# A change to a kernel

A Trainium2 kernel in raw Bass for eight cores. Each change is traced through the code before it is run; then its result is given, and at the end why.

## The inputs

From the reference program:

~~~python
D_MODEL = 1024
BATCH = 1
SEQ = 512
DEPTH = 1
MLA_HEADS = 8
MLA_Q_LORA = 256
MLA_KV_LORA = 128
MLA_NOPE = 64
MLA_ROPE = 32
MLA_V = 64
Q_BLOCK = 128
ROPE_THETA = 10000.0
SWA_HEADS = 8
SWA_KV_HEADS = 2
SWA_HD = 64
WINDOW = 128
BLOCK = 128
REL_BUCKETS = 32
REL_MAX_DIST = 128
MEM_LEN = 256
MEM_HEADS = 4
MEM_HD = 128
N_BRANCH = 3
D_FF = 4 * D_MODEL
EPS = 1e-6
IN_SIZES = (
    MLA_Q_LORA,
    MLA_KV_LORA + MLA_ROPE,
    SWA_HEADS * SWA_HD,
    SWA_KV_HEADS * SWA_HD,
    SWA_KV_HEADS * SWA_HD,
    MEM_HEADS * MEM_HD,
    N_BRANCH * D_MODEL,
)
IN_COLS = sum(IN_SIZES)
kernel_name = "hybrid_mla_swa_mem_gated_block"
_drawn_inputs = setup_inputs
def setup_inputs(seed: int = 0) -> dict:
    key = jax.random.key(seed)
    ks = jax.random.split(key, 24)
    def nrm(k, shape, scale):
        return jax.random.normal(k, shape, jnp.float32) * scale
    def gain(k, shape):
        return 1.0 + 0.02 * jax.random.normal(k, shape, jnp.float32)
    L, D = DEPTH, D_MODEL
    return {
        "x": nrm(ks[0], (BATCH, SEQ, D), 1.0),
        "mem": nrm(ks[1], (BATCH, MEM_LEN, D), 1.0),
        "rel_bias": nrm(ks[2], (REL_BUCKETS, SWA_HEADS), 0.5),
        "attn_norm": gain(ks[3], (L, D)),
        "mem_norm": gain(ks[4], (L, D)),
        "w_in": nrm(ks[5], (L, D, IN_COLS), D ** -0.5),
        "b_gate": nrm(ks[6], (L, N_BRANCH * D), 0.02),
        "mla_q_norm": gain(ks[7], (L, MLA_Q_LORA)),
        "w_uq": nrm(ks[8], (L, MLA_Q_LORA, MLA_HEADS * (MLA_NOPE + MLA_ROPE)), MLA_Q_LORA ** -0.5),
        "mla_kv_norm": gain(ks[9], (L, MLA_KV_LORA)),
        "w_ukv": nrm(ks[10], (L, MLA_KV_LORA, MLA_HEADS * (MLA_NOPE + MLA_V)), MLA_KV_LORA ** -0.5),
        "attn_sinks": nrm(ks[11], (L, SWA_HEADS), 0.5),
        "w_mem_kv": nrm(ks[12], (L, D, 2 * MEM_HEADS * MEM_HD), D ** -0.5),
        "w_o_mla": nrm(ks[13], (L, MLA_HEADS * MLA_V, D), (MLA_HEADS * MLA_V) ** -0.5),
        "w_o_swa": nrm(ks[14], (L, SWA_HEADS * SWA_HD, D), (SWA_HEADS * SWA_HD) ** -0.5),
        "w_o_mem": nrm(ks[15], (L, MEM_HEADS * MEM_HD, D), (MEM_HEADS * MEM_HD) ** -0.5),
        "w_out": nrm(ks[16], (L, D, D), D ** -0.5),
        "mlp_norm": gain(ks[17], (L, D)),
        "w_up": nrm(ks[18], (L, D, D_FF), D ** -0.5),
        "w_down": nrm(ks[19], (L, D_FF, D), D_FF ** -0.5),
        "final_norm": gain(ks[20], (D,)),
    }
def setup_inputs(seed=0):
    import zlib
    import numpy as np
    out = dict(_drawn_inputs(seed))
    spreads = {}
    factors = {'attn_norm': 8.0,
     'mem_norm': 8.0,
     'b_gate': 8.0,
     'mla_q_norm': 8.0,
     'mla_kv_norm': 8.0,
     'attn_sinks': 169.847,
     'mlp_norm': 9.898,
     'final_norm': 25.964}
    for name, (base, spread) in spreads.items():
        noise = np.random.default_rng([zlib.crc32(name.encode()), seed]).standard_normal(out[name].shape)
        drawn = base * np.exp(spread * noise) if base else spread * noise
        out[name] = __import__('jax').numpy.asarray(drawn.astype(out[name].dtype))
    for name, factor in factors.items():
        out[name] = (out[name] * factor).astype(out[name].dtype)
    return out
~~~

## The kernel

This version passes the check below. Parts that the changes do not touch are left out, as marked.

~~~python
from contextlib import ExitStack
import numpy as np
import concourse.bass as bass
from concourse import mybir
F32 = mybir.dt.float32
F32R = mybir.dt.float32r
ALU = mybir.AluOpType
ACT = mybir.ActivationFunctionType
AX_X = mybir.AxisListType.X
P = 128
CORES = 8
D, S, M, FF = 1024, 512, 256, 4096
TOK = S // CORES
KD = D // P
HALF = D // 2
EPS = 1e-6
NEG = -(2.0 ** 100)
HM, DM = 4, 128
HS, DS, GS = 8, 64, 2
RS = HS // GS
HA, NOPE, ROPE, DV = 8, 64, 32, 64
QL, KVL = 256, 128
BUCKETS, WINDOW = 32, 128
KT = S // P
KW = 3 * TOK
OWN = 2 * TOK
DIST = 256
COL_KV = QL
COL_QS = COL_KV + KVL + ROPE
COL_KS = COL_QS + HS * DS
COL_VS = COL_KS + GS * DS
COL_QM = COL_VS + GS * DS
COL_G = COL_QM + HM * DM
NKV = KVL + ROPE + 2 * GS * DS
MLA, SWA, MEM = range(3)
PANEL = 4 * D
SLOTS = 7
SPLIT = 3
HPANEL = PANEL // 2
PANELS = (["w_mk", "w_mv", "w_kv", "w_cq", ("w_q", 0), ("w_q", 1)]
# ... lines 41 to 46 left out
PANEL_AT = {name: n for n, name in enumerate(PANELS)}
MLP0 = PANEL_AT[("w_up", 0)]
WIDTH = {"w_cq": KD * QL}
KV_HALF = KD // 2 * NKV
PACED = len(PANELS) - 7
def slot(n):
    return n if n < 2 else (2, 3, 4, 5, 0, 1, 6)[(n - 2) % SLOTS]
def before(n):
    return [slot(m) for m in range(n)].count(slot(n))
WHOLE = slice(0, HALF)
LAST_COLS = [slice(0, 256), slice(256, HALF)]
PIECES = [[(0, 2 * D, [(0, WHOLE), (1, WHOLE)]), (2 * D, 4 * D, [(2, WHOLE), (3, WHOLE)])],
          [(k * D, k * D + D, [(k, WHOLE)]) for k in range(3)]
          + [(3 * D + HALF * n, 3 * D + HALF * n + HALF, [(3, cols)]) for n, cols in enumerate(LAST_COLS)]]
C_ID, C_TRI, C_KCOS, C_KSIN, C_QCOS, C_QSIN, C_PARTS, C_HALVES, C_END = np.cumsum(
    [0, P, TOK, KT * 16, KT * 16, 16, 16, 3, 2]).tolist()
GM = 32
G_ATTN, G_MEM, G_Q, G_KV, G_MLP, G_END = np.cumsum([0, KD, KD, 2, 1, KD]).tolist()
U_QN, U_QR, U_UK, U_UV, U_END = np.cumsum(
    [0, 2 * HA * NOPE, 2 * HA * ROPE, HA // 2 * KVL, HA * DV]).tolist()
def hybrid_layer(nc, a):
    with ExitStack() as ctx:
        place = [-(-nc.sbuf_base // 32) * 32]
        def sb(name, width, at=None, dt=F32):
            off = place[0] if at is None else at
            if at is None:
                place[0] += -(-4 * width // 32) * 32
                assert place[0] <= nc.sbuf_usable_end, (name, place[0])
            return nc.alloc_sbuf_tensor_at(name, [P, width], dt, offset=off)[:, :], off
        def sem(name):
            return ctx.enter_context(nc.semaphore(name))
        ring, ring_at = sb("ring", SLOTS * PANEL)
        x_at, sq_at = ring_at + 4 * (SLOTS - 1) * PANEL, ring_at + 4 * (SLOTS - 2) * PANEL
        xT = sb("xT", KD * S, x_at)[0].rearrange("p (k n) -> p k n", k=KD)
        sq_x = sb("sq_x", KD * S, sq_at)[0].rearrange("p (k n) -> p k n", k=KD)
        sq_m = sb("sq_m", KD * M, sq_at - 4 * PANEL)[0].rearrange("p (k n) -> p k n", k=KD)
        rows_sb, _ = sb("rows_sb", DIST)
        gm, gm_at = sb("gm", GM + KD * M)
        gains, mT_at = gm[:, 0:G_END], gm_at + 4 * GM
        mT = gm[:, GM:].rearrange("p (k n) -> p k n", k=KD)
        x_lo = sb("x_lo", KD * S, x_at, F32R)[0].rearrange("p (k n) -> p k n", k=KD)
        m_lo = sb("m_lo", KD * M, ring_at + 4 * (3 * PANEL + KD * QL), F32R)[0].rearrange("p (k n) -> p k n", k=KD)
        w_lo = [sb(f"w_lo{n}", HPANEL, ring_at + 4 * HPANEL * n, F32R)[0] for n in range(2 * SPLIT)]
# ... lines 90 to 93 left out
        late = [early_at]
        def over(name, width, dt=F32):
            off = late[0]
            late[0] += -(-4 * width // 32) * 32
            return sb(name, width, off, dt)[0], off
        tab, _ = sb("tab", C_END)
        rel, _ = sb("rel", HS)
        hot, _ = sb("hot", DIST)
        mla_mask, _ = sb("mla_mask", S)
        pair, _ = sb("pair", P)
        seen, _ = sb("seen", S, early_at)
        sinks, _ = sb("sinks", RS)
        w_mla, _ = sb("w_mla", U_END)
        vec, vec_at = sb("vec", HALF)
        vec_parts, _ = sb("vec_parts", HALF, vec_at, F32R)
        vec_hi, _ = sb("vec_hi", HALF, mT_at, F32R)
        by_half, _ = sb("by_half", P, None, F32R)
        ones, _ = sb("ones", P)
        neg_half, _ = sb("neg_half", 1)
        km_flat, km_at = sb("kmT", HM * M)
        kmT = km_flat.rearrange("p (h n) -> p h n", h=HM)
        vm_flat, _ = sb("vm", 2 * HM * DM)
        vm = vm_flat.rearrange("p (t n) -> p t n", t=2)
        rep_m, _ = sb("rep_m", M)
        own = sb("own", KD * TOK)[0].rearrange("p (k n) -> p k n", k=KD)
        x_own, _ = sb("x_own", HALF)
        kvs = sb("kvs", 2 * 2 * GS * DS)[0].rearrange("p (t n) -> p t n", t=2)
        ckv = sb("ckv", KT * KVL)[0].rearrange("p (t n) -> p t n", t=KT)
        kr = sb("kr", KT * ROPE)[0].rearrange("p (t f n) -> p t f n", t=KT, f=2)
        ckvT_hi, ckvT_at = sb("ckvT_hi", S, None, F32R)
        kpeT, kpeT_at = sb("kpeT", S, None, F32R)
        ckvT_lo, _ = sb("ckvT_lo", S, mT_at, F32R)
        kpe_hi, _ = sb("kpe_hi", S, mT_at + 4 * HALF, F32R)
        qpe_hi, _ = sb("qpe_hi", HA * TOK, mT_at + 4 * HALF * 2, F32R)
        qpeT = sb("qpeT", HA * TOK, mT_at + 4 * HALF * 3, F32R)[0].rearrange("p (j n) -> p j n", j=4)
        bias = sb("bias", RS * KW)[0].rearrange("p (r n) -> p r n", r=RS)
        qsm, merge_at = over("qsm", HALF)
        cq, _ = over("cq", P)
        cqT = over("cqT", 2 * TOK)[0].rearrange("p (k n) -> p k n", k=2)
        qmT = over("qmT", 2 * P)[0].rearrange("p (i n) -> p i n", i=2)
        qsT = over("qsT", RS * P)[0].rearrange("p (r n) -> p r n", r=RS)
        ksT = over("ksT", GS * KW)[0].rearrange("p (g n) -> p g n", g=GS)
# ... lines 136 to 138 left out
        p_swa = over("p_swa", RS * KW)[0].rearrange("p (r n) -> p r n", r=RS)
# ... lines 140 to 158 left out
        y, _ = over("y", HALF)
# ... lines 160 to 165 left out
        x1, _ = sb("x1", HALF, kpeT_at)
        fgain, _ = sb("fgain", HALF, p_mla_at + 4 * HALF)
        out_sb, _ = sb("out_sb", HALF, p_mla_at + 4 * HALF * 2)
        junk, _ = sb("junk", HALF, p_mla_at + 4 * HALF * 3)
        junk_kv, _ = sb("junk_kv", P)
# ... lines 171 to 177 left out
        later = tab[:, C_TRI:C_TRI + TOK]
        def both(table, n, width):
            return table.rearrange("p (t n) -> p t n", n=16).unsqueeze(2).broadcast_to([width, n, 2, 16])
        def slot_of(name):
            n = slot(PANEL_AT[name])
            return ring[:, n * PANEL:(n + 1) * PANEL]
        ps = ctx.enter_context(nc.psum_tensor("ps", [P, 8 * 512], F32))
        def bank(n, lo=0, hi=512):
            return ps[:, 512 * n + lo:512 * n + hi]
        skew = nc.dram_tensor("skew", [HS, DIST], F32)
        slot_in = [sem(f"slot_in{n}") for n in range(SLOTS)]
        half_in = [sem(f"half_in{n}") for n in range(SLOTS)]
        last_in = [[sem(f"last_in{n}_{k}") for k in range(len(PIECES[n]))] for n in range(2)]
        panel_used, half_used, whi_done, wlo_done = sem("panel_used"), sem("half_used"), sem("whi_done"), sem("wlo_done")
        mhi_done, mlo_done, xhi_done, xlo_done = sem("mhi_done"), sem("mlo_done"), sem("xhi_done"), sem("xlo_done")
        rowhi_done, rowlo_done, vec_in, half_set = sem("rowhi_done"), sem("rowlo_done"), sem("vec_in"), sem("half_set")
        kpehi_done, qpehi_done, half_ready = sem("kpehi_done"), sem("qpehi_done"), sem("half_ready")
        ckvhi_done, qahi_done = sem("ckvhi_done"), sem("qahi_done")
        rep_done, own_step, own_turned, own_kept = sem("rep_done"), sem("own_step"), sem("own_turned"), sem("own_kept")
        seen_ready, mask_step, pair_done = sem("seen_ready"), sem("mask_step"), sem("pair_done")
        half_q_ready = sem("half_q_ready")
        mem_in, x_in = [sem("mem_in0"), sem("mem_in1")], [sem("x_in0"), sem("x_in1")]
        tab_in, quarter_in, rel_in, late_in = sem("tab_in"), sem("quarter_in"), sem("rel_in"), sem("late_in")
        ones_set = sem("ones_set")
        rows_ready, rows_copied, rows_out, bias_in, bias_done = (
            sem("rows_ready"), sem("rows_copied"), sem("rows_out"), sem("bias_in"), sem("bias_done"))
        mrs_spread, xrs_spread = sem("mrs_spread"), sem("xrs_spread")
        msq_done, madd_done, mss_ready, mrs_step = (
            sem("msq_done"), sem("madd_done"), sem("mss_ready"), sem("mrs_step"))
        xsq_done, xadd_done, xss_ready, xrs_step = (
            sem("xsq_done"), sem("xadd_done"), sem("xss_ready"), sem("xrs_step"))
        km_copied, vm_copied = sem("km_copied"), sem("vm_copied")
# ... lines 210 to 242 left out
        def arrived(n):
            return slot_in[slot(n)], 16 * (before(n) + (slot(n) >= SPLIT))
        def arrived_too(n):
            return half_in[slot(n)], 16 * ([slot(m) for m in range(MLP0, n + 1)].count(slot(n)) + (slot(n) < 2 * SPLIT))
        def whole(name):
            return panel_used, PANEL_AT[name] + 1
        block = ctx.enter_context(nc.Block())
        @block.sync
        def _(sp):
            def load_half(n):
                src = a["w_mk_second"] if n == 1 else a[PANELS[n // 2]][n % 2]
                sp.dma_start(ring[:, HPANEL * n:HPANEL * n + src.shape[-1]], src).then_inc(half_in[n], 16)
            def landed_for(n, piece):
                if n == len(PANELS) - 2:
                    return (arrived_too(n - 2), arrived(n - 1))[piece]
                return (arrived_too(n - 2), (last_in[0][0], 16), (last_in[0][0], 16), (last_in[0][1], 16), (last_in[0][1], 16))[piece]
            def load(n, half_after=None):
                name = PANELS[n]
                if before(n):
                    sp.wait_ge(panel_used, max(m for m in range(n) if slot(m) == slot(n)) + 1)
                src = a[name] if isinstance(name, str) else a[name[0]][name[1]]
                width = WIDTH.get(name, PANEL) if n < MLP0 else PANEL // 2
                sp.dma_start(slot_of(name)[:, 0:width], src if n < MLP0 else src[0]).then_inc(slot_in[slot(n)], 16)
                if half_after:
                    sp.wait_ge(*half_after)
                if n >= MLP0:
                    sp.dma_start(slot_of(name)[:, width:], src[1]).then_inc(half_in[slot(n)], 16)
# ... lines 270 to 272 left out
            for j, landed in enumerate((half_in[0], quarter_in)):
                at = slice(HPANEL // 2 * j, HPANEL // 2 * j + HPANEL // 2)
                sp.dma_start(ring[:, at], a["w_mk_first"][j]).then_inc(landed, 16)
            load_half(1)
            load_half(2)
            sp.dma_start(tab, a["tab"]).then_inc(tab_in, 16)
            load_half(3)
            for j in range(2):
                sp.dma_start(xT[:, 4 * j:4 * j + 4, :], a["xT"][j]).then_inc(x_in[j], 16)
            load_half(4)
            load_half(5)
            load(3)
            sp.dma_start(w_mla, a["w_mla"]).then_inc(late_in, 16)
            sp.wait_ge(ones_set, 2)
            for b in range(4):
                sp.dma_start(vec[32 * b:32 * b + 4, :], a["vec"][4 * b:4 * b + 4, :]).then_inc(vec_in, 16)
            sp.dma_start(sinks, a["sinks"]).then_inc(late_in, 16)
            sp.wait_ge(mss_ready, 1)
            load(4)
            sp.wait_ge(rows_out, 16)
            for g in range(GS):
                sp.dma_start(bias[TOK * g:TOK * g + TOK, :, :],
                             bass.AP(skew, RS * g * DIST, [[1, TOK], [DIST, RS], [1, KW]])).then_inc(bias_in, 16)
            load(6)
            sp.wait_ge(xss_ready, 1)
            load(5)
            load(7)
            sp.wait_ge(panel_used, SPLIT)
            for n in range(8, PACED):
                load(n)
            for n in range(PACED, len(PANELS) - 2):
                sp.wait_ge(*arrived_too(n - 2))
                load(n, arrived(n - 1))
            for n in (len(PANELS) - 2, len(PANELS) - 1):
                name = PANELS[n]
                sp.wait_ge(panel_used, n - SLOTS + 1)
                for piece, (lo, hi, parts) in enumerate(PIECES[n == len(PANELS) - 1]):
                    if n == len(PANELS) - 2:
                        src = a["w_down"][name[1]][piece]
                    else:
                        src = a["w_last"][piece] if parts[0][1] == WHOLE else a["w_last_cols"][LAST_COLS.index(parts[0][1])]
                    sp.wait_ge(*landed_for(n, piece))
                    sp.dma_start(slot_of(name)[:, lo:hi], src).then_inc(last_in[n - len(PANELS)][piece], 16)
            sp.wait_ge(out_ready, 1)
            sp.dma_start(a["out"][:, 0:HALF // 2], out_sb[:, 0:HALF // 2]).then_inc(out_done, 16)
            sp.wait_ge(out_done, 32)
        @block.gpsimd
        def _(pool):
            pool.memset(ones, 1.0).then_inc(ones_set, 1)
            pool.memset(vec, 0.0).then_inc(ones_set, 1)
            def rsqrt(buf, step):
                rows, n = buf.shape
                pool.wait_ge(half_ready, 1)
                pool.wait_ge(step, 1)
                pool.tensor_tensor(buf, buf, neg_half[0:rows, :].broadcast_to([rows, n]), ALU.pow).then_inc(step, 1)
            rsqrt(st["rs_m"], mrs_step)
            rsqrt(st["rs_x"], xrs_step)
            rsqrt(st["rs_kv"], kvrs_step)
            rsqrt(st["rs_q"], cqrs_step)
            rsqrt(st["rs1"], rs1_step)
            rsqrt(st["rs2"], rs2_step)
        @block.tensor
        def _(pe):
            def panel(name):
                pe.wait_ge(*arrived(PANEL_AT[name]))
                return slot_of(name)
            def dense(acc, name, act_of, first, last, ks=range(4)):
                w = panel(name).rearrange("p (k n) -> p k n", k=4)
                for k in ks:
                    if k == 2 and PANEL_AT[name] >= MLP0:
                        pe.wait_ge(*arrived_too(PANEL_AT[name]))
                    for half in range(2):
                        ins = pe.matmul(acc[TOK * half:TOK * half + TOK, :], act_of(k),
                                        w[:, k, HALF * half:HALF * half + HALF],
                                        start=first and k == 0, stop=last and k == 3)
                if 3 in ks:
                    ins.then_inc(panel_used, 1)
            def last_dense(acc, n, act_of):
                final = n == len(PANELS) - 1
                for piece, (lo, hi, parts) in enumerate(PIECES[final]):
                    pe.wait_ge(last_in[final][piece], 16)
                    w = slot_of(PANELS[n])[:, lo:hi].rearrange("p (k f n) -> p k f n", k=len(parts), f=2)
                    for at, (k, cols) in enumerate(parts):
                        for half in range(2):
                            ins = pe.matmul(acc[TOK * half:TOK * half + TOK, cols], act_of(k), w[:, at, half, :],
                                            start=False, stop=final and cols == LAST_COLS[-1])
                ins.then_inc(panel_used, 1)
            def mm3(dst, l_hi, l_lo, r_hi, r_lo, first, last):
                pe.matmul(dst, l_hi, r_hi, start=first, stop=False)
                pe.matmul(dst, l_lo, r_hi, start=False, stop=False)
                return pe.matmul(dst, l_hi, r_lo, start=False, stop=last)
            def split_half(n, k, blocks):
                width = HPANEL if n < 4 else KV_HALF
                if k % (blocks // 2) == 0:
                    pe.wait_ge(wlo_done, 2 * n + 1 + k // (blocks // 2))
                return [buf[:, 0:width].rearrange("p (k n) -> p k n", k=blocks)[:, k, :]
                        for buf in (w_hi[n % 2], w_lo[n])]
            def vector(acc, b, last):
                at = slice(32 * b, 32 * b + 4)
                return pe.matmul(acc, by_half[at, :], vec_parts[at, :], start=True, stop=last)
            def gate_half(b, j, n, ks=range(4)):
                if j == 0:
                    vector(bank(n), b, False)
                dense(bank(n), ("w_gate", 2 * b + j), lambda k: own[:, 4 * j + k, :], False, j == 1, ks)
            def square_sums(n, sq, tiles):
                for t in range(tiles):
                    last = pe.matmul(bank(n, 2 * t, 2 * t + 2), sq[:, 0, P * t:P * t + P], ones[:, 0:2], start=True, stop=True)
                return last
            def spread(dst, rstd, eye):
                return pe.matmul(dst, rstd.broadcast_to([rstd.shape[0], P]), eye, start=True, stop=True)
            pe.wait_ge(ones_set, 2)
            for _ in range(20):
                pe.matmul(bank(0, 0, P), ones, ones, start=True, stop=True)
            pe.wait_ge(rel_in, 48)
            pe.matmul(bank(7), ones[0:1, :], seen[0:1, :], start=True, stop=True).then_inc(seen_ready, 1)
            pe.matmul(bank(6, 0, DIST)[0:HS, :], rel[0:BUCKETS + 1, :], hot[0:BUCKETS + 1, :],
                      start=True, stop=True).then_inc(rows_ready, 1)
            for _ in range(20):
                pe.matmul(bank(0, 0, P), ones, ones, start=True, stop=True)
            for n in range(2):
                for i in range(2):
                    for k in range(KD):
                        if n == 0 and i == 0:
                            pe.wait_ge(mlo_done, k + 1)
                        w_h, w_l = split_half(n, k, KD) if i == 0 else [
# ... lines 398 to 404 left out
            for n in range(2, 4):
# ... lines 406 to 413 left out
                if n == 2:
                    pe.wait_ge(tab_in, 16)
                    pe.wait_ge(mrs_step, 2)
                    for t in range(2):
# ... lines 418 to 420 left out
            for k in range(KD):
                if k % 4 == 0:
                    pe.wait_ge(own_step, k // 4 + 1)
                half, c = divmod(k, 4)
                last = pe.transpose(bank(1 - half, P * c, P * c + P)[0:TOK, :], own[:, k, :], ident)
            last.then_inc(own_turned, 1)
            pe.wait_ge(rows_copied, 1)
            pe.wait_ge(mask_step, 1)
            for n in range(4, 2 * SPLIT):
                for t in range(KT):
                    width = NKV if t < 2 else KVL + ROPE
                    if n == 4 and t == 2:
                        pe.wait_ge(own_kept, 2)
                    if n == 5 and t == 0:
                        pe.wait_ge(km_copied, 2)
                        pe.wait_ge(xadd_done, 3)
                        square_sums(3, sq_x, KT).then_inc(xss_ready, 1)
                    if n == 5 and t == 2:
                        pe.wait_ge(xrs_step, 2)
# ... lines 440 to 543 left out
            SCORE_BANK = [2, 5, 0, 1]
            def mla_scores(j0):
                for j in (j0, j0 + 1):
                    q_hi, q_lo = [q[:, j, :, :].rearrange("p e n -> p (e n)") for q in (qaT_hi, qaT_lo)]
                    mm3(bank(SCORE_BANK[j]), q_hi, q_lo, ckvT_hi, ckvT_lo, True, False)
                    pe.matmul(bank(SCORE_BANK[j]), qpeT[:, j, :], kpeT, start=False, stop=True).then_inc(sa_ready, 1)
# ... lines 550 to 576 left out
            def window_out(g, e):
                return bank(7, 256 + P * g, 256 + P * g + P)[DS * e:DS * e + DS, :].rearrange("p (r n) -> p r n", r=2)
# ... lines 579 to 587 left out
            PT_BANK = [6, 3, 2, 7]
            def turn_mla(j):
                pe.wait_ge(pa_done, j + 1)
                for t in range(KT):
                    last = pe.transpose(bank(PT_BANK[j], P * t, P * t + P), p_mla[:, j, P * t:P * t + P], ident)
                last.then_inc(pta_ready, 1)
# ... lines 594 to 613 left out
            def turn(src, banks, cs, ready):
                for c in cs:
                    ins = pe.transpose(bank(banks[c // 2], P * (c % 2), P * (c % 2) + P), src[:, P * c:P * c + P], ident)
                ins.then_inc(ready, 1)
# ... lines 618 to 647 left out
            def turn_up(i):
                pe.wait_ge(relu_done, i + 1)
                if i >= 2:
                    pe.wait_ge(ut_done, i - 1)
                for c in range(4):
                    last = pe.transpose(bank(2 + i % 2, P * c, P * c + P), u[i % 2][:, P * c:P * c + P], ident)
                last.then_inc(ut_ready, 1)
            def down(i, j):
                pe.wait_ge(ut_done, i + 1)
                at = slice(TOK * j, TOK * j + TOK)
                if i < 3:
                    dense(bank(6), ("w_down", 2 * i + j), lambda k: uT[i][:, k, at], False, False)
                else:
                    last_dense(bank(6), len(PANELS) - 2 + j, lambda k: uT[i][:, k, at])
# ... lines 662 to 681 left out
        def _(act):
# ... lines 683 to 685 left out
            def split_w(n, pieces=(0, 1)):
                width = (HPANEL if n < 4 else KV_HALF) // 2
                act.wait_ge(half_in[n], 16)
                if n >= 2:
                    act.wait_ge([half_used, panel_used][n % 2], n // 2)
                for p in pieces:
                    if n == 0 and p == 1:
                        act.wait_ge(quarter_in, 16)
                    act.activation(w_hi[n % 2][:, width * p:width * p + width],
                                   ring[:, HPANEL * n + width * p:HPANEL * n + width * p + width],
                                   ACT.Copy).then_inc(whi_done, 1)
            act.wait_ge(ones_set, 1)
            act.activation(neg_half, ones[:, 0:1], ACT.Copy, scale=-0.5).then_inc(half_ready, 1)
            for j in range(2):
                act.wait_ge(mem_in[j], 16)
                for k in range(4 * j, 4 * j + 4):
                    act.activation(m_hi[:, k, :], mT[:, k, :], ACT.Copy,
                                   scale=gains[:, G_MEM + k:G_MEM + k + 1]).then_inc(mhi_done, 1)
                split_w(0, (j,))
            split_w(1)
            for j in range(2):
                act.activation(sq_m[:, 4 * j:4 * j + 4, :], mT[:, 4 * j:4 * j + 4, :], ACT.Square).then_inc(msq_done, 1)
            act.wait_ge(rows_ready, 1)
            act.activation(rows_sb[0:HS, :], bank(6, 0, DIST)[0:HS, :], ACT.Copy).then_inc(rows_copied, 1)
            act.wait_ge(rows_copied, 1)
            act.dma_start(skew.ap(), rows_sb[0:HS, :]).then_inc(rows_out, 16)
            split_w(2)
            split_w(3)
            def square_x(j):
                act.wait_ge(x_in[j // 2], 16)
                act.activation(sq_x[:, 2 * j:2 * j + 2, :], xT[:, 2 * j:2 * j + 2, :], ACT.Square).then_inc(xsq_done, 1)
            def raise_x(j):
                for k in range(4 * j, 4 * j + 4):
                    act.activation(x_hi[:, k, :], xT[:, k, :], ACT.Copy,
                                   scale=gains[:, G_ATTN + k:G_ATTN + k + 1]).then_inc(xhi_done, 1)
# ... lines 721 to 728 left out
            for half in range(2):
                act.activation(x_own[TOK * half:TOK * half + TOK, :], bank(1 - half)[0:TOK, :], ACT.Copy).then_inc(own_kept, 1)
            split_w(5)
            act.wait_ge(*whole("w_mv"))
# ... lines 733 to 737 left out
            KV_BANK = [6, 7, 0, 1]
# ... lines 739 to 756 left out
            def tanh(b, n):
                act.wait_ge(*whole(("w_gate", 2 * b + 1)))
                act.activation(gate[b], bank(n), ACT.Tanh, scale=0.5).then_inc(gate_done, 1)
# ... lines 760 to 786 left out
            def exp_mla(j):
                act.wait_ge(nega_done, j + 1)
                act.activation(p_mla[:, j, :], p_mla[:, j, :], ACT.Exp, bias=st["neg_a"][:, j:j + 1],
                               accum_out=st["sum_a"][:, j:j + 1]).then_inc(expa_done, 1)
# ... lines 791 to 802 left out
            PT_BANK = [6, 3, 2, 7]
# ... lines 804 to 829 left out
        def _(dve):
# ... lines 831 to 833 left out
            def mean(dst, src, width, step):
                dve.tensor_scalar(dst, src, 1.0 / width, EPS, ALU.mult, ALU.add).then_inc(step, 1)
            def bits(ap):
                return ap.bitcast(F32)
            def split_w(n, pieces=(0, 1)):
                width = (HPANEL if n < 4 else KV_HALF) // 2
                for p in pieces:
                    at = slice(width * p, width * p + width)
                    dve.wait_ge(whi_done, 2 * n + p + 1)
                    dve.tensor_tensor(w_lo[n][:, at], ring[:, HPANEL * n + width * p:HPANEL * n + width * p + width],
                                      bits(w_hi[n % 2][:, at]), ALU.subtract).then_inc(wlo_done, 1)
            def copy_km(j):
                dve.wait_ge(*(whole("w_mk") if j else (half_used, 1)))
                dve.tensor_tensor(kmT[:, 2 * j:2 * j + 2, :], bank(2 + j).rearrange("p (h n) -> p h n", h=2),
                                  rep_m.unsqueeze(1).broadcast_to([P, 2, M]), ALU.mult).then_inc(km_copied, 1)
            def fold(sq, step):
                for n, blocks in enumerate((4, 2, 1)):
                    if n:
                        dve.wait_ge(step, n)
                    dve.tensor_tensor(sq[:, 0:blocks, :], sq[:, 0:blocks, :], sq[:, blocks:2 * blocks, :],
                                      ALU.add).then_inc(step, 1)
            for j in range(2):
                for k in range(4 * j, 4 * j + 4):
                    dve.wait_ge(mhi_done, k + 1)
                    dve.scalar_tensor_tensor(m_lo[:, k, :], mT[:, k, :], gains[:, G_MEM + k:G_MEM + k + 1],
                                             bits(m_hi[:, k, :]), ALU.mult, ALU.subtract).then_inc(mlo_done, 1)
                split_w(0, (j,))
            split_w(1)
            dve.wait_ge(seen_ready, 1)
            dve.tensor_copy(mla_mask, bank(7)).then_inc(mask_step, 1)
            dve.wait_ge(msq_done, 2)
            fold(sq_m, madd_done)
            split_w(2)
            dve.wait_ge(tab_in, 16)
            dve.wait_ge(mask_step, 1)
            own_keys = mla_mask[:, OWN:OWN + TOK]
            dve.tensor_tensor(own_keys, own_keys, later, ALU.add).then_inc(mask_step, 1)
            dve.wait_ge(ones_set, 2)
            dve.tensor_tensor(pair.rearrange("p (f n) -> p f n", f=2), ident[:, 0:TOK].unsqueeze(1).broadcast_to([P, 2, TOK]),
                              ident[:, TOK:P].unsqueeze(1).broadcast_to([P, 2, TOK]), ALU.add).then_inc(pair_done, 1)
            for half in range(2):
                at = slice(TOK * half, TOK * half + TOK)
                dve.tensor_scalar(by_half[:, at], ones[:, at], tab[:, C_HALVES + half:C_HALVES + half + 1], None,
                                  ALU.mult).then_inc(half_set, 1)
            dve.wait_ge(mss_ready, 1)
            mean(st["rs_m"], bank(0, 0, 4)[:, 0::2], D, mrs_step)
            split_w(3)
            def split_x(j):
                ks = slice(4 * j, 4 * j + 4)
                dve.wait_ge(x_in[j], 16)
                dve.tensor_copy(own[:, ks, :], xT[:, ks, OWN + TOK - 1:OWN - 1:-1]).then_inc(own_step, 1)
                dve.wait_ge(own_step, j + 1)
                dve.wait_ge(xsq_done, 2 * j + 2)
                for k in range(4 * j, 4 * j + 4):
                    dve.wait_ge(xhi_done, k + 1)
                    dve.scalar_tensor_tensor(x_lo[:, k, :], xT[:, k, :], gains[:, G_ATTN + k:G_ATTN + k + 1],
                                             bits(x_hi[:, k, :]), ALU.mult, ALU.subtract).then_inc(xlo_done, 1)
# ... lines 891 to 902 left out
            dve.tensor_tensor(own, own, gains[:, G_ATTN:G_ATTN + KD].unsqueeze(2).broadcast_to([P, KD, TOK]),
                              ALU.mult).then_inc(own_step, 2)
            dve.wait_ge(xss_ready, 1)
            mean(st["rs_x"], bank(3, 0, 2 * KT)[:, 0::2], D, xrs_step)
            dve.wait_ge(xrs_spread, 1)
            dve.wait_ge(own_step, 4)
            dve.tensor_tensor(own, own, bank(3, 256, 256 + TOK)[:, ::-1].unsqueeze(1).broadcast_to([P, KD, TOK]),
                              ALU.mult).then_inc(own_step, 2)
            def parts(dst, src, hi, n):
                return dve.scalar_tensor_tensor(dst, bits(hi), tab[:, C_PARTS + n:C_PARTS + n + 1], src, ALU.mult, ALU.add)
            dve.wait_ge(rowhi_done, 1)
            parts(vec_parts, vec, vec_hi, 0).then_inc(rowlo_done, 1)
            dve.wait_ge(bias_in, 32)
            dve.tensor_tensor(bias[:, :, 0:OWN], bias[:, :, 0:OWN],
                              mla_mask[:, 0:OWN].unsqueeze(1).broadcast_to([P, RS, OWN]),
                              ALU.add).then_inc(bias_done, 1)
            KV_BANK = [6, 7, 0, 1]
            for t in range(KT):
                dve.wait_ge(*(whole("w_kv") if t == KT - 1 else (kv_ready, t + 1)))
                if t < 2:
                    rows = P if t == 0 else TOK
                    dve.tensor_scalar(kvs[0:rows, t, :], bank(KV_BANK[t], KVL + ROPE, NKV)[0:rows, :],
                                      st["rs_x"][0:rows, t:t + 1], None, ALU.mult).then_inc(kvs_done, 1)
                dve.tensor_scalar(kr[:, t, :, :].rearrange("p f n -> p (f n)"), bank(KV_BANK[t], KVL, KVL + ROPE),
                                  st["rs_x"][:, t:t + 1], None, ALU.mult).then_inc(kr_copied, 1)
            dve.wait_ge(kvsq_done, KT)
            mean(st["rs_kv"], st["ss_kv"], KVL, kvrs_step)
            def rotate(buf, b_cos, b_sin, cos, sin, dst, step):
                def like(part):
                    rows, n, copies, _, width = dst.shape
                    return part.unsqueeze(2).broadcast_to([rows, n, copies, width])
                dve.tensor_tensor(b_cos, buf, cos, ALU.mult).then_inc(step, 1)
                dve.tensor_tensor(b_sin, buf, sin, ALU.mult).then_inc(step, 1)
                dve.wait_ge(step, 2)
                dve.tensor_tensor(dst[..., 0, :], like(b_cos[:, :, 0, :]), like(b_sin[:, :, 1, :]),
                                  ALU.subtract).then_inc(step, 1)
                dve.tensor_tensor(dst[..., 1, :], like(b_cos[:, :, 1, :]), like(b_sin[:, :, 0, :]),
                                  ALU.add).then_inc(step, 1)
# ... lines 941 to 943 left out
            dve.wait_ge(kvrs_step, 2)
            dve.tensor_tensor(ckv, ckv, st["rs_kv"].unsqueeze(2).broadcast_to([P, KT, KVL]), ALU.mult).then_inc(ckv_done, 1)
            dve.wait_ge(half_q_ready, 1)
            mean(st["rs_q"], bank(2, 256, 257), QL, cqrs_step)
# ... lines 948 to 952 left out
            dve.tensor_tensor(cqT, bank(2, 0, P).rearrange("p (k n) -> p k n", k=2),
                              gains[:, G_Q:G_Q + 2].unsqueeze(2).broadcast_to([P, 2, TOK]), ALU.mult).then_inc(cqt_done, 1)
            dve.wait_ge(sm_ready, 1)
            dve.tensor_reduce(st["mx_m"], bank(2).rearrange("p (i n) -> p i n", i=2), AX_X, ALU.max).then_inc(mstep, 1)
            dve.wait_ge(mstep, 1)
            dve.tensor_scalar(st["neg_m"], st["mx_m"], -DM ** -0.5, None, ALU.mult).then_inc(mstep, 1)
            dve.wait_ge(ss_ready, 1)
            dve.wait_ge(bias_done, 1)
            for n in range(2):
                dve.scalar_tensor_tensor(p_swa[:, 2 * n:2 * n + 2, :].rearrange("p r n -> p (r n)"), bank(n, 0, 2 * KW),
                                         DS ** -0.5, bias[:, 2 * n:2 * n + 2, :].rearrange("p r n -> p (r n)"),
                                         ALU.mult, ALU.add).then_inc(ss_added, 1)
            dve.wait_ge(ss_added, 2)
            dve.tensor_reduce(st["mx_s"], p_swa, AX_X, ALU.max).then_inc(sw_step, 1)
            dve.wait_ge(sw_step, 1)
            dve.wait_ge(late_in, 16 * 2)
            dve.tensor_tensor(st["top_s"], st["mx_s"], sinks, ALU.max).then_inc(sw_step, 1)
            dve.wait_ge(sw_step, 2)
            dve.tensor_scalar(st["neg_s"], st["top_s"], -1.0, None, ALU.mult).then_inc(sw_step, 1)
            dve.tensor_tensor(st["snk"], sinks, st["top_s"], ALU.subtract).then_inc(sw_step, 1)
            dve.wait_ge(qn_done, 1)
            dve.tensor_copy(qr[0:TOK].rearrange("p h f n -> p (h f n)"), bank(3, 256, 512)[0:TOK, :]).then_inc(qr_copied, 1)
            dve.wait_ge(qr_copied, 1)
            def every(table):
                return table.unsqueeze(1).unsqueeze(1).broadcast_to([TOK, HA, 2, 16])
# ... lines 978 to 980 left out
            dve.scalar_tensor_tensor(ckvT_lo, bank(4), gains[:, G_KV:G_KV + 1], bits(ckvT_hi),
                                     ALU.mult, ALU.subtract).then_inc(ckvt_done, 1)
            dve.wait_ge(kpehi_done, 1)
            parts(kpeT, bank(6), kpe_hi, 1).then_inc(kpet_done, 1)
# ... lines 985 to 1002 left out
            SCORE_BANK = [2, 5, 0, 1]
            def scores_mla(j):
                dve.wait_ge(sa_ready, j + 1)
                if j == 0:
                    dve.wait_ge(mask_step, 2)
                dve.scalar_tensor_tensor(p_mla[:, j, :], bank(SCORE_BANK[j]), (NOPE + ROPE) ** -0.5, mla_mask,
                                         ALU.mult, ALU.add).then_inc(sa_added, 1)
                dve.wait_ge(sa_added, j + 1)
                dve.tensor_reduce(st["mx_a"][:, j:j + 1], p_mla[:, j, :], AX_X, ALU.max).then_inc(mxa_done, 1)
                dve.wait_ge(mxa_done, j + 1)
                dve.tensor_scalar(st["neg_a"][:, j:j + 1], st["mx_a"][:, j:j + 1], -1.0, None, ALU.mult).then_inc(nega_done, 1)
            def probs_mla(j):
                dve.wait_ge(expa_done, j + 1)
                dve.reciprocal(st["inv_a"][:, j:j + 1], st["sum_a"][:, j:j + 1]).then_inc(inva_done, 1)
                dve.wait_ge(inva_done, j + 1)
                dve.tensor_scalar(p_mla[:, j, :], p_mla[:, j, :], st["inv_a"][:, j:j + 1], None, ALU.mult).then_inc(pa_done, 1)
# ... lines 1019 to 1069 left out
def tables(core):
    tab = np.zeros((P, C_END), np.float32)
    tab[:, C_ID:C_ID + P] = np.eye(P)
    row = np.arange(P)
# ... lines 1074 to 1082 left out
    tab[:, C_KSIN:C_QCOS] = sin[pos].reshape(KT, P, 16).transpose(1, 0, 2).reshape(P, -1)
    tab[:, C_QCOS:C_QSIN], tab[:, C_QSIN:C_PARTS] = cos[query], sin[query]
    for n, low in enumerate((row % 32 // 2 == 1, row // 64 == 1, row // 32 % 2 == 1)):
        tab[:, C_PARTS + n] = np.where(low, -1.0, 0.0)
    for half in range(2):
        tab[:, C_HALVES + half] = row % 2 == half
    return tab
def buckets():
    d = KW - 1 - np.arange(DIST)
    exact = BUCKETS // 2
    n = np.maximum(d, 1).astype(np.float32)
    large = exact + (np.log(n / exact) / np.float32(np.log(WINDOW / exact)) * (BUCKETS - exact)).astype(np.int32)
    bucket = np.where(d < exact, np.maximum(d, 0), np.minimum(large, BUCKETS - 1))
    hot = bucket[None, :] == np.arange(BUCKETS)[:, None]
    return np.concatenate([hot, np.where((d >= 0) & (d < WINDOW), 0.0, NEG)[None, :]]).astype(np.float32)
def panels(w):
    k, n = w.shape
    return np.ascontiguousarray(w.reshape(k // 512, 4, P, n).transpose(0, 2, 1, 3)).reshape(k // 512, P, 4 * n)
def blocks(w):
    k, n = w.shape
    return np.ascontiguousarray(w.reshape(k // P, P, n).transpose(1, 0, 2)).reshape(P, -1)
def parted(w, n):
    return np.ascontiguousarray(w.reshape(*w.shape[:-1], n, -1).swapaxes(-3, -2))
def kernel(**inputs):
# ... lines 1107 to 1123 left out
    shared = {
# ... lines 1125 to 1142 left out
        "vec": np.tile(np.concatenate([i["b_gate"][0].reshape(3, 1, 2, HALF), i["final_norm"].reshape(1, 1, 2, HALF)]),
# ... lines 1144 to 1152 left out
    arrays = {name: nc.dram_tensor(name, v.shape, F32, kind="ExternalInput").ap() for name, v in maps[0].items()}
    arrays["out"] = nc.dram_tensor("out", (P, HALF), F32, kind="ExternalOutput").ap()
# ... lines 1155 to 1159 left out
~~~

## The check

Each version is built for the chip and then run in the instruction-level simulator with its race detector on. The run must end, and the outputs must be finite and agree with the reference within bounds. A version can fail by a data race, a semaphore race, a deadlock, NaN or inf, wrong values, a read of memory that it has not written, or a refusal by the build. The simulator fills memory that was never written with NaN and refuses most reads of bytes that still belong to an earlier tile.

## Change 1, to the kernel above

~~~diff
--- before.py
+++ after.py
@@ -58,8 +58,9 @@
 PIECES = [[(0, 2 * D, [(0, WHOLE), (1, WHOLE)]), (2 * D, 4 * D, [(2, WHOLE), (3, WHOLE)])],
           [(k * D, k * D + D, [(k, WHOLE)]) for k in range(3)]
           + [(3 * D + HALF * n, 3 * D + HALF * n + HALF, [(3, cols)]) for n, cols in enumerate(LAST_COLS)]]
-C_ID, C_TRI, C_KCOS, C_KSIN, C_QCOS, C_QSIN, C_PARTS, C_HALVES, C_END = np.cumsum(
-    [0, P, TOK, KT * 16, KT * 16, 16, 16, 3, 2]).tolist()
+C_ID, C_TRI, C_KCOS, C_KSIN, C_QCOS, C_QSIN, C_PARTS, C_HALVES, C_MOVE, C_STAY, C_END = np.cumsum(
+    [0, P, TOK, KT * 16, KT * 16, 16, 16, 3, 2, 5, 5]).tolist()
+SHIFTS, WIDE = 5, 3 * TOK + 31
 GM = 32
 G_ATTN, G_MEM, G_Q, G_KV, G_MLP, G_END = np.cumsum([0, KD, KD, 2, 1, KD]).tolist()
 U_QN, U_QR, U_UK, U_UV, U_END = np.cumsum(
@@ -80,7 +81,6 @@
         xT = sb("xT", KD * S, x_at)[0].rearrange("p (k n) -> p k n", k=KD)
         sq_x = sb("sq_x", KD * S, sq_at)[0].rearrange("p (k n) -> p k n", k=KD)
         sq_m = sb("sq_m", KD * M, sq_at - 4 * PANEL)[0].rearrange("p (k n) -> p k n", k=KD)
-        rows_sb, _ = sb("rows_sb", DIST)
         gm, gm_at = sb("gm", GM + KD * M)
         gains, mT_at = gm[:, 0:G_END], gm_at + 4 * GM
         mT = gm[:, GM:].rearrange("p (k n) -> p k n", k=KD)
@@ -117,8 +117,10 @@
         rep_m, _ = sb("rep_m", M)
         own = sb("own", KD * TOK)[0].rearrange("p (k n) -> p k n", k=KD)
         x_own, _ = sb("x_own", HALF)
-        kvs = sb("kvs", 2 * 2 * GS * DS)[0].rearrange("p (t n) -> p t n", t=2)
+        kvs, kvs_at = sb("kvs", 2 * 2 * GS * DS)
+        kvs = kvs.rearrange("p (t n) -> p t n", t=2)
         ckv = sb("ckv", KT * KVL)[0].rearrange("p (t n) -> p t n", t=KT)
+        shifted = sb("shifted", RS * WIDE, kvs_at)[0].rearrange("p (r n) -> p r n", r=RS)
         kr = sb("kr", KT * ROPE)[0].rearrange("p (t f n) -> p t f n", t=KT, f=2)
         ckvT_hi, ckvT_at = sb("ckvT_hi", S, None, F32R)
         kpeT, kpeT_at = sb("kpeT", S, None, F32R)
@@ -126,7 +128,7 @@
         kpe_hi, _ = sb("kpe_hi", S, mT_at + 4 * HALF, F32R)
         qpe_hi, _ = sb("qpe_hi", HA * TOK, mT_at + 4 * HALF * 2, F32R)
         qpeT = sb("qpeT", HA * TOK, mT_at + 4 * HALF * 3, F32R)[0].rearrange("p (j n) -> p j n", j=4)
-        bias = sb("bias", RS * KW)[0].rearrange("p (r n) -> p r n", r=RS)
+        bias = sb("bias", RS * WIDE)[0].rearrange("p (r n) -> p r n", r=RS)
         qsm, merge_at = over("qsm", HALF)
         cq, _ = over("cq", P)
         cqT = over("cqT", 2 * TOK)[0].rearrange("p (k n) -> p k n", k=2)
@@ -184,7 +186,6 @@
         ps = ctx.enter_context(nc.psum_tensor("ps", [P, 8 * 512], F32))
         def bank(n, lo=0, hi=512):
             return ps[:, 512 * n + lo:512 * n + hi]
-        skew = nc.dram_tensor("skew", [HS, DIST], F32)
         slot_in = [sem(f"slot_in{n}") for n in range(SLOTS)]
         half_in = [sem(f"half_in{n}") for n in range(SLOTS)]
         last_in = [[sem(f"last_in{n}_{k}") for k in range(len(PIECES[n]))] for n in range(2)]
@@ -199,8 +200,8 @@
         mem_in, x_in = [sem("mem_in0"), sem("mem_in1")], [sem("x_in0"), sem("x_in1")]
         tab_in, quarter_in, rel_in, late_in = sem("tab_in"), sem("quarter_in"), sem("rel_in"), sem("late_in")
         ones_set = sem("ones_set")
-        rows_ready, rows_copied, rows_out, bias_in, bias_done = (
-            sem("rows_ready"), sem("rows_copied"), sem("rows_out"), sem("bias_in"), sem("bias_done"))
+        rows_ready, rows_copied, shift_step, bias_done = (
+            sem("rows_ready"), sem("rows_copied"), sem("shift_step"), sem("bias_done"))
         mrs_spread, xrs_spread = sem("mrs_spread"), sem("xrs_spread")
         msq_done, madd_done, mss_ready, mrs_step = (
             sem("msq_done"), sem("madd_done"), sem("mss_ready"), sem("mrs_step"))
@@ -289,14 +290,10 @@
             sp.dma_start(sinks, a["sinks"]).then_inc(late_in, 16)
             sp.wait_ge(mss_ready, 1)
             load(4)
-            sp.wait_ge(rows_out, 16)
-            for g in range(GS):
-                sp.dma_start(bias[TOK * g:TOK * g + TOK, :, :],
-                             bass.AP(skew, RS * g * DIST, [[1, TOK], [DIST, RS], [1, KW]])).then_inc(bias_in, 16)
             load(6)
+            load(7)
             sp.wait_ge(xss_ready, 1)
             load(5)
-            load(7)
             sp.wait_ge(panel_used, SPLIT)
             for n in range(8, PACED):
                 load(n)
@@ -326,6 +323,23 @@
                 pool.wait_ge(step, 1)
                 pool.tensor_tensor(buf, buf, neg_half[0:rows, :].broadcast_to([rows, n]), ALU.pow).then_inc(step, 1)
             rsqrt(st["rs_m"], mrs_step)
+            pool.wait_ge(rows_copied, 2)
+            pool.wait_ge(tab_in, 16)
+            width = WIDE
+            for n in range(SHIFTS):
+                by = 16 >> n
+                width -= by
+                if n:
+                    pool.wait_ge(shift_step, 2 * n)
+                pool.tensor_scalar(shifted[:, :, 0:width], bias[:, :, by:by + width], tab[:, C_MOVE + n:C_MOVE + n + 1], None,
+                                   ALU.mult).then_inc(shift_step, 1)
+                pool.wait_ge(shift_step, 2 * n + 1)
+                pool.scalar_tensor_tensor(bias[:, :, 0:width], bias[:, :, 0:width], tab[:, C_STAY + n:C_STAY + n + 1],
+                                          shifted[:, :, 0:width], ALU.mult, ALU.add).then_inc(shift_step, 1)
+            pool.wait_ge(shift_step, 2 * SHIFTS)
+            pool.wait_ge(mask_step, 1)
+            pool.tensor_tensor(bias[:, :, 0:OWN], bias[:, :, 0:OWN],
+                               mla_mask[:, 0:OWN].unsqueeze(1).broadcast_to([P, RS, OWN]), ALU.add).then_inc(bias_done, 1)
             rsqrt(st["rs_x"], xrs_step)
             rsqrt(st["rs_kv"], kvrs_step)
             rsqrt(st["rs_q"], cqrs_step)
@@ -384,11 +398,14 @@
             for _ in range(20):
                 pe.matmul(bank(0, 0, P), ones, ones, start=True, stop=True)
             pe.wait_ge(rel_in, 48)
-            pe.matmul(bank(7), ones[0:1, :], seen[0:1, :], start=True, stop=True).then_inc(seen_ready, 1)
-            pe.matmul(bank(6, 0, DIST)[0:HS, :], rel[0:BUCKETS + 1, :], hot[0:BUCKETS + 1, :],
-                      start=True, stop=True).then_inc(rows_ready, 1)
-            for _ in range(20):
-                pe.matmul(bank(0, 0, P), ones, ones, start=True, stop=True)
+            pe.matmul(bank(1), ones[0:1, :], seen[0:1, :], start=True, stop=True).then_inc(seen_ready, 1)
+            for r in range(RS):
+                for q in range(4):
+                    head = RS * (q // 2) + r
+                    last = pe.matmul(bank(6 + r // 2, 256 * (r % 2), 256 * (r % 2) + WIDE)[32 * q:32 * q + 32, :],
+                                     rel[0:BUCKETS + 1, head:head + 1].broadcast_to([BUCKETS + 1, 32]),
+                                     hot[0:BUCKETS + 1, 32 * (q % 2):32 * (q % 2) + WIDE], start=True, stop=True)
+            last.then_inc(rows_ready, 1)
             for n in range(2):
                 for i in range(2):
                     for k in range(KD):
@@ -424,7 +441,7 @@
                 half, c = divmod(k, 4)
                 last = pe.transpose(bank(1 - half, P * c, P * c + P)[0:TOK, :], own[:, k, :], ident)
             last.then_inc(own_turned, 1)
-            pe.wait_ge(rows_copied, 1)
+            pe.wait_ge(rows_copied, 2)
             pe.wait_ge(mask_step, 1)
             for n in range(4, 2 * SPLIT):
                 for t in range(KT):
@@ -705,11 +722,11 @@
             split_w(1)
             for j in range(2):
                 act.activation(sq_m[:, 4 * j:4 * j + 4, :], mT[:, 4 * j:4 * j + 4, :], ACT.Square).then_inc(msq_done, 1)
+            split_w(2)
             act.wait_ge(rows_ready, 1)
-            act.activation(rows_sb[0:HS, :], bank(6, 0, DIST)[0:HS, :], ACT.Copy).then_inc(rows_copied, 1)
-            act.wait_ge(rows_copied, 1)
-            act.dma_start(skew.ap(), rows_sb[0:HS, :]).then_inc(rows_out, 16)
-            split_w(2)
+            for n in range(2):
+                act.activation(bias[:, 2 * n:2 * n + 2, :], bank(6 + n).rearrange("p (r n) -> p r n", r=2)[:, :, 0:WIDE],
+                               ACT.Copy).then_inc(rows_copied, 1)
             split_w(3)
             def square_x(j):
                 act.wait_ge(x_in[j // 2], 16)
@@ -860,7 +877,7 @@
                 split_w(0, (j,))
             split_w(1)
             dve.wait_ge(seen_ready, 1)
-            dve.tensor_copy(mla_mask, bank(7)).then_inc(mask_step, 1)
+            dve.tensor_copy(mla_mask, bank(1)).then_inc(mask_step, 1)
             dve.wait_ge(msq_done, 2)
             fold(sq_m, madd_done)
             split_w(2)
@@ -912,10 +929,7 @@
                 return dve.scalar_tensor_tensor(dst, bits(hi), tab[:, C_PARTS + n:C_PARTS + n + 1], src, ALU.mult, ALU.add)
             dve.wait_ge(rowhi_done, 1)
             parts(vec_parts, vec, vec_hi, 0).then_inc(rowlo_done, 1)
-            dve.wait_ge(bias_in, 32)
-            dve.tensor_tensor(bias[:, :, 0:OWN], bias[:, :, 0:OWN],
-                              mla_mask[:, 0:OWN].unsqueeze(1).broadcast_to([P, RS, OWN]),
-                              ALU.add).then_inc(bias_done, 1)
+            dve.wait_ge(bias_done, 1)
             KV_BANK = [6, 7, 0, 1]
             for t in range(KT):
                 dve.wait_ge(*(whole("w_kv") if t == KT - 1 else (kv_ready, t + 1)))
@@ -959,8 +973,8 @@
             dve.wait_ge(ss_ready, 1)
             dve.wait_ge(bias_done, 1)
             for n in range(2):
-                dve.scalar_tensor_tensor(p_swa[:, 2 * n:2 * n + 2, :].rearrange("p r n -> p (r n)"), bank(n, 0, 2 * KW),
-                                         DS ** -0.5, bias[:, 2 * n:2 * n + 2, :].rearrange("p r n -> p (r n)"),
+                dve.scalar_tensor_tensor(p_swa[:, 2 * n:2 * n + 2, :], bank(n, 0, 2 * KW).rearrange("p (r n) -> p r n", r=2),
+                                         DS ** -0.5, bias[:, 2 * n:2 * n + 2, 0:KW],
                                          ALU.mult, ALU.add).then_inc(ss_added, 1)
             dve.wait_ge(ss_added, 2)
             dve.tensor_reduce(st["mx_s"], p_swa, AX_X, ALU.max).then_inc(sw_step, 1)
@@ -1086,6 +1100,9 @@
         tab[:, C_PARTS + n] = np.where(low, -1.0, 0.0)
     for half in range(2):
         tab[:, C_HALVES + half] = row % 2 == half
+    for n in range(SHIFTS):
+        tab[:, C_MOVE + n] = row % 32 & 16 >> n != 0
+        tab[:, C_STAY + n] = 1 - tab[:, C_MOVE + n]
     return tab
 def buckets():
     d = KW - 1 - np.arange(DIST)
~~~

### Trace

1. The hunks in order:
 - Constants: `tab` gains C_MOVE and C_STAY (5 columns each); SHIFTS=5, WIDE=223.
 - SBUF: `rows_sb` goes; `shifted` (4×223 floats) is placed at `kvs_at`; `bias` grows from 4×192 to 4×223.
 - DRAM and semaphores: `skew`, `rows_out`, `bias_in` go; `shift_step` is new.
 - SP: the two bias loads go; `load(7)` moves before `xss_ready`.
 - Pool: a five-step shift of `bias`, then the mask add, between rsqrt of rs_m and of rs_x.
 - PE: `seen` goes to bank 1; 16 matmuls into banks 6 and 7; 20 warm-up matmuls go; `rows_copied` is awaited at 2.
 - ACT: `split_w(2)` moves ahead; two copies from banks 6 and 7 into `bias`.
 - DVE: mask copy from bank 1; a `bias_done` wait before the KV loop; the score add uses 3-D views.
 - Host: MOVE/STAY columns filled.

2. Values. Before, `bias[64g+i, r, w]` was `skew[4g+r, i+w]`. Now p = 32q+i', head = 4(q//2)+r, and the moving operand is `hot[0:33, 32(q%2) : 32(q%2)+223]`, ending at 255 of 256. Before shifting, a cell holds row(head, 32(q%2)+w); adding p%32 to w gives row(head, 32(q%2)+p%32+w), and i = 32(q%2)+p%32 since g = q//2. The head and offset agree.

3. Shift loop. n=0: by 16, width 207, reads bias[16:223]. n=1: by 8, width 199, reads [8:207]. n=2: by 4, width 195. n=3: by 2, width 193. n=4: by 1, width 192, reads [1:193]. Each read stays inside the preceding valid width; the final 192 is KW. `row % 32 & 16 >> n != 0` parses as ((row%32) & (16>>n)) != 0, because shift binds tighter than `&` and `&` tighter than `!=`. STAY is one minus that. Can 0 times NEG yield NaN? -(2^100) is finite, so the product is a signed zero; the later mask sum reaches at most -2^101.

4. Pool ordering. The Trainium skill's GPSIMD page says consecutive Pool instructions are no barrier between cores. Here each multiply awaits `shift_step` 2n and each merge awaits 2n+1; the mask add awaits 10. At n=2: wait 4, multiply to 5, wait 5, merge to 6. The only incrementer is Pool itself, one instruction outstanding, so no threshold can be met by a stray increment. The merge writes `bias` in place at identical addresses. All operands are SBUF fp32, with [P,1] scalars from `tab`, loaded under `tab_in` 16. Pool touches no PSUM. Whether the builder takes `scalar_tensor_tensor` on Pool is not stated in the Trainium skill; this remains a small risk.

5. Does `shifted` collide with kvs and ckv? kvs is 512 floats (2048 B), ckv directly follows with 2048 B; shifted needs 3568 B of the 4096, so kr is untouched. DVE writes kvs only after `dve.wait_ge(bias_done, 1)`. The ckv writer is in left-out lines, probably ACT with an rs_x scale. rs_x becomes final by `rsqrt(st["rs_x"], xrs_step)`, issued after `pool.wait_ge(shift_step, 2 * SHIFTS)`; any consumer that awaits that value is behind the last read of shifted. The later DVE scaling of ckv is behind `bias_done` too. The exact ACT wait is unseen.

6. The 16 matmuls. lhsT is `rel[0:33, head]` broadcast to 32 columns, as `spread` broadcasts rstd; output is 223 columns at 0 or 256, ending at 479, partitions 32q. The tensor engine page permits output starts 0/32/64/96. All share row tile 0, so the row-tile bank conflict does not arise. Two `start=True` groups share a bank and quadrant, but each is a single matmul, and `start` clears bits rather than data. Matmuls complete in order, so `rows_ready` on the last covers all. ACT then reads [:, :, 0:223] of all 128 partitions, every cell written, and fills bias completely before `rows_copied` 2.

7. Banks 6 and 7 reuse. KV_BANK starts at 6 and 7; PE awaits `rows_copied` 2 before that loop. Bank 1's next visible writer is the transpose for half 0, behind `own_step` 1. DVE increments that after `dve.wait_ge(mask_step, 1)`, hence after the mask copy. The hidden spread near mrs_step is behind the DVE mean, again later than that wait. Visible mem work uses bank 0 and banks 2 and 3; the vm banks are left out, so nothing printed claims bank 1 earlier. The dropped warm-ups wrote only bank 0.

8. SP. slot(7) = 1, before(7) = 1, so `load(7)` awaits `panel_used` 2. Slot 1 held w_mv and its w_lo halves 2 and 3; that count means their matmuls finished. sq_x is in slot 5, x_lo in 6, sq_m in 4, m_lo in 3: none touches slot 1. `arrived(7)` is slot_in[1] at 16, incremented only by that load so far. The removed `rows_out` and `bias_in` waits guarded only skew and the bias DMA.

9. Could there be a cycle? SP at `load(7)` needs panel 1 done, hence splits 2 and 3 and `mrs_step` 2. Pool's rs_m rsqrt precedes its new waits. ACT's `split_w(2)` awaits `half_used` 1, from PE's half 0, which depends on splits 0 and 1's start and mlo only; sq_m squares, needed by DVE's fold, still come first. ACT's `rows_ready` comes from PE before half 0. Pool needs rows_copied 2, tab_in, mask_step 1, all independent of xrs_step. DVE awaiting `bias_done` therefore proceeds. No cycle on the printed lines.

10. Mask add and consumers. Pool reads `mla_mask[:, 0:128]`; DVE's own_keys add writes 128 to 191, disjoint. The score add takes bank(n, 0, 384) as [P,2,192], bias [P,2,192] and p_swa [P,2,192]: shapes match, and it awaits `bias_done`.

11. Space: rows_sb frees 1024 B; bias adds 496 B; tab goes from 357 to 367 floats, 1440 to 1472 B padded. The total falls.

12. No fault was found. The riskiest new access is `shifted` over kvs/ckv, closed by the `bias_done` wait for kvs and by the Pool order before xrs_step for ckv, as far as the lines show. Residual doubt lies in the Pool instruction's legality, the column tile at 96, and unseen bank 1 or ckv lines. The forecast is that it will pass.

Verdict before the run: it passes the check (chance of passing: 83 in 100).

### Result

The version was refused by the build.

~~~text
ValueError: I-299: Engine Pool is invalid for TensorScalarPtr instruction. Must be DVE. A scalar_tensor_tensor runs only on the Vector engine (DVE), and the compiler refuses the program. Use nc.vector.scalar_tensor_tensor
  line 1172, in kernel: hybrid_layer(nc, arrays)
  line 316, in hybrid_layer: @block.gpsimd
  line 337, in _: pool.scalar_tensor_tensor(bias[:, :, 0:width], bias[:, :, 0:width], tab[:, C_STAY + n:C_STAY + n + 1],
~~~

## Trying a fix

Step 4 of the trace left this as a small risk: whether Pool accepts `scalar_tensor_tensor`. Error I-299 refuses exactly the merge at line 337, the product of `bias` with the `C_STAY` column plus `shifted`. The repair can supply that multiply and add in forms Pool accepts, with a semaphore wait between them, and recount `shift_step`.

~~~diff
--- before.py
+++ after.py
@@ -331,11 +331,14 @@
                 width -= by
                 if n:
-                    pool.wait_ge(shift_step, 2 * n)
+                    pool.wait_ge(shift_step, 3 * n)
                 pool.tensor_scalar(shifted[:, :, 0:width], bias[:, :, by:by + width], tab[:, C_MOVE + n:C_MOVE + n + 1], None,
                                    ALU.mult).then_inc(shift_step, 1)
-                pool.wait_ge(shift_step, 2 * n + 1)
-                pool.scalar_tensor_tensor(bias[:, :, 0:width], bias[:, :, 0:width], tab[:, C_STAY + n:C_STAY + n + 1],
-                                          shifted[:, :, 0:width], ALU.mult, ALU.add).then_inc(shift_step, 1)
-            pool.wait_ge(shift_step, 2 * SHIFTS)
+                pool.wait_ge(shift_step, 3 * n + 1)
+                pool.tensor_scalar(bias[:, :, 0:width], bias[:, :, 0:width], tab[:, C_STAY + n:C_STAY + n + 1], None,
+                                   ALU.mult).then_inc(shift_step, 1)
+                pool.wait_ge(shift_step, 3 * n + 2)
+                pool.tensor_tensor(bias[:, :, 0:width], bias[:, :, 0:width], shifted[:, :, 0:width],
+                                   ALU.add).then_inc(shift_step, 1)
+            pool.wait_ge(shift_step, 3 * SHIFTS)
             pool.wait_ge(mask_step, 1)
             pool.tensor_tensor(bias[:, :, 0:OWN], bias[:, :, 0:OWN],
~~~

Pool now runs only `tensor_scalar`, a form the build accepted just before line 337, and `tensor_tensor`, which `rsqrt` already uses. Each round counts three, so the waits stand at 3n, 3n+1, 3n+2 and finally 15; the in-place multiply follows the read into `shifted`. Values and space are unchanged. The refusal came before the PE block was built, so the 32-column matmuls at partition 96 and hidden users of bank 1 or `ckv` remain the main risk. Chance of passing: 80 in 100.

The patched version passed the check.

The run confirms that the build takes the two calls in place of one and that the whole check passes; the patched version was not run on a chip. The patch cures the fault and keeps the shift on Pool, at five more Pool instructions and waits. The forecast's "Pool now runs only" holds inside the shift loop: Pool also issues `pool.memset(ones, 1.0)`. The printed Pool lines show no other fused call to mend.

## Why change 1 failed

The deciding rule comes from the message: the build takes a `scalar_tensor_tensor` on the Vector engine alone, whatever its shapes, semaphore counts and ordering. Before the change nothing tested it here: `bias` was filled by DMA from `skew`, its mask was added on DVE, and the printed fused calls were all issued on `dve`.

On a chip. The build refuses this version, so no program exists and nothing reaches a chip.

The trace in hindsight. Step 4 went wrong. It reached the deciding line and ranked the builder's acceptance of `scalar_tensor_tensor` on Pool as "a small risk". A question left open was treated as near permission, and step 12 carried it as residual doubt under a forecast of a pass.

The printed code gave a hint: every other printed `scalar_tensor_tensor` is issued on `dve`, while the passing kernel's Pool program prints only `memset` and `tensor_tensor`. The call was a new opcode on that engine. That does not prove a refusal, since `tensor_scalar` was new there too and the patched version passes with it, but it should have ranked the line as the leading risk. The rule itself had to be known.

Step 9 also misstates a dependency: "splits 0 and 1's start" names one split too many, for on the printed lines PE's half 0 waits for `wlo_done` 1 and 2, both from split 0. Step 11 pads `tab` but not `bias`: 3568 B pads to 3584 B, so `bias` adds 512 B and not 496 B, and the total still falls. The shift widths of step 3 and the bank 6 and 7 arithmetic of step 6 recount correctly.

To carry over. When a change moves arithmetic to Pool, compare each opcode with those that Pool already issues in passing code: the builder refuses a fused `scalar_tensor_tensor` there, though a `tensor_scalar` multiply followed by a `tensor_tensor` add, on fp32 operands in SBUF, is accepted.
